# Transformer block step: retention, differential and cross attention, feed-forward

A Trainium2 kernel in Tile, and a series of changes to it. Each change is traced through the code, then its result is given.

The kernel runs one transformer block over 512 prompt tokens and 64 sample tokens (eight samples of eight). Most input projections run as Strassen products in PSUM, and their results go to DRAM tensors such as `qd`, `gd`, `rawd` and the key and value outputs. A loop over eight heads then does retention (`ret_dense`, `ret_head`, and `ret_gate` for heads 0 to 4; a short loop after it gates heads 5 to 7), prompt attention (`diff_prompt`) and one sample's paged attention (`sample_unit`), and the mixed rows feed the output projection, cross attention and feed-forward stages. The tensor engine writes PSUM banks, the vector and scalar engines evacuate them, and DMA queues move data to and from DRAM. Tile pools with tagged slots, and semaphores generated from each tile's accesses, order all of this.

## The inputs

The reference program's inputs, by name, type and shape:

~~~text
x_prompt: float32 [1, 512, 2048]
x_sample: float32 [8, 8, 2048]
cache_k: float32 [1, 80, 128, 8, 128]
cache_v: float32 [1, 80, 128, 8, 128]
state_ret: float32 [1, 8, 8, 128, 128]
cache_mem_k: float32 [1, 8, 256, 4, 128]
cache_mem_v: float32 [1, 8, 256, 4, 128]
page_table: int32 [8, 8]
mem_prompt: float32 [1, 256, 2048]
rel_bias: float32 [32, 8]
norm_pre_mix: float32 [1, 2048]
norm_post_mix: float32 [1, 2048]
norm_pre_x: float32 [1, 2048]
norm_post_x: float32 [1, 2048]
norm_pre_ffn: float32 [1, 2048]
norm_post_ffn: float32 [1, 2048]
norm_mem: float32 [1, 2048]
w_in: float32 [1, 2048, 7168]
w_out: float32 [1, 2048, 2048]
ret_gn: float32 [1, 1024]
diff_gn: float32 [1, 1024]
lam_q1: float32 [1, 64]
lam_k1: float32 [1, 64]
lam_q2: float32 [1, 64]
lam_k2: float32 [1, 64]
w_xq: float32 [1, 2048, 512]
w_xk: float32 [1, 2048, 512]
w_xv: float32 [1, 2048, 512]
w_xo: float32 [1, 512, 2048]
w_gate: float32 [1, 2048, 5632]
w_up: float32 [1, 2048, 5632]
w_down: float32 [1, 5632, 2048]
~~~

## The kernel

This version passes the check below. Parts that the changes do not touch are left out, as marked.

~~~python
import math
from contextlib import ExitStack
from types import SimpleNamespace
import numpy as np
import concourse.bacc as bacc
import concourse.bass as bass
import concourse.tile as tile
from concourse import mybir
from concourse._compat import with_exitstack
from concourse.bass_utils import run_bass_kernel_spmd
from concourse.masks import make_identity
F32 = mybir.dt.float32
F32R = mybir.dt.float32r
I32 = mybir.dt.int32
U32 = mybir.dt.uint32
AF = mybir.ActivationFunctionType
ALU = mybir.AluOpType
AX = mybir.AxisListType
PSUM = bass.MemoryType.PSUM
DRAM = bass.MemoryType.DRAM
P = 128
D = 2048
KT = D // P
TP, NB, TS = 512, 8, 8
NS = NB * TS
T = TP + NS
HN = T // 2
PAST = 1024
NPG = PAST // P
NPHYS = 80
NMEM = 256
XH = 4
DFF = 5632
FT = DFF // P
NFC = 5
EPS = 1e-6
LAM_INIT = 0.8 - 0.6 * math.exp(-0.3 * 0)
NEG = -1e30
BW = 640
GPM, GQM, GPX, GQX, GPF, GQF, GMEM, GRET, GDIF = 0, 16, 32, 48, 64, 80, 96, 112, 120
@with_exitstack
def step_kernel(ctx: ExitStack, tc: tile.TileContext, a: dict, o: dict):
    nc = tc.nc
    V, S, G, TE, SY = nc.vector, nc.scalar, nc.gpsimd, nc.tensor, nc.sync
    def act(out, in_, func, **kw):
        S.activation(out, in_, func, **kw)
    cp = ctx.enter_context(tc.tile_pool(name="cp", bufs=1))
    wp = ctx.enter_context(tc.tile_pool(name="wp", bufs=2))
    tg = ctx.enter_context(tc.tile_pool(name="tg", bufs=5))
    ap_ = ctx.enter_context(tc.tile_pool(name="acts", bufs=1))
    dp = ctx.enter_context(tc.tile_pool(name="dp", bufs=1, space=DRAM))
    ident = cp.tile([P, P], F32, name="ident")
    make_identity(nc, ident)
    ones = cp.tile([P, P], F32, name="ones")
    G.memset(ones, 1.0)
    epst = cp.tile([P, 1], F32, name="epst")
    G.memset(epst, EPS)
    gains = cp.tile([P, 128], F32, name="gains")
    SY.dma_start(gains, a["gains"])
    mixd = dp.tile([KT, P, T], F32, name="mixd")
    x1d = dp.tile([KT, P, T], F32, name="x1d")
    x2d = dp.tile([KT, P, T], F32, name="x2d")
    fd = dp.tile([FT, P, T], F32, name="fd")
    def bank(name):
        return pa.tile([P, 512], F32, tag="a", name=name)
    def t576(name):
        return tg.tile([P, T], F32, tag="t576", name=name)
    def halves(t):
        return t.rearrange("p (h n) -> p h n", h=2)
    def wraw(src, name, n=1024):
        raw = wp.tile([P, 1024], F32, tag="wraw", name=f"wr_{name}", bufs=3)
        SY.dma_start(raw[:, :n], src.rearrange("p a b -> p (a b)") if len(src.shape) == 3 else src)
        return raw[:, :n]
    def wsplit(raw, name, n=1024):
        hi = wp.tile([P, 1024], F32R, tag="whi", name=f"wh_{name}")[:, :n]
        act(hi, raw, AF.Copy)
        lo = wp.tile([P, 1024], F32R, tag="wlo", name=f"wl_{name}")[:, :n]
# ... lines 78 to 80 left out
    def wload(src, name, n=1024):
        return wsplit(wraw(src, name, n), name, n)
# ... lines 83 to 89 left out
    def xhalves(hi, lo):
        return (hi[:, :HN], lo[:, :HN]), (hi[:, HN:], lo[:, HN:])
# ... lines 92 to 96 left out
    def dpair(name):
        t = pd.tile([P, 2, 512], F32, tag="d", name=name)
        outs = [(t[:, 0, :HN], 0), (t[:, 1, :HN], 1)]
        return outs, [(t[:, :, :HN], halves)]
    def apair(name, bk=None):
        t0, t1 = (bk or bank)(name + "a"), (bk or bank)(name + "b")
        outs = [(t0[:, :HN], 0), (t1[:, :HN], 1)]
        return outs, [(t0[:, :HN], lambda t: t[:, :HN]), (t1[:, :HN], lambda t: t[:, HN:T])]
# ... lines 105 to 115 left out
    def gemm_group(src, xs, evacs, name, order, prep, prs=None, pre=None, raw=None):
# ... lines 117 to 134 left out
        for j in range(nb):
            evacs[j](prs[j][1] if raw is None else None)
    def raw_evac(dst, parts, eng=0):
        for i, (ps, vw) in enumerate(parts):
            if i % 2 < eng:
# ... lines 140 to 142 left out
    def bcast_rstd(accs, out, n, width, tag, bk=None, dve=True):
# ... lines 144 to 157 left out
        r = cp.tile([P, 8], F32, tag="rsm", name=f"{tag}_r", bufs=2)
# ... lines 159 to 181 left out
    SL = [f"ac{i}" for i in range(32)] + [f"sx{i}" for i in range(24)]
    spool = {}
    def slot(i, name, dtype=F32):
        pool = ap_ if i < 32 else spool["s2"]
        return pool.tile([P, T], dtype, tag=SL[i], name=name)
    acts = [None] * KT
    def new_act(k, nm):
        hi, lo = slot(k, f"{nm}h{k}", F32R), slot(16 + k, f"{nm}l{k}", F32R)
        acts[k] = xhalves(hi, lo)
        return hi, lo
    NAT = list(range(KT))
    def opslot(op, st):
        return op * 8 + st
    O11, O2H, O2L, OAH, OAL, OBH, OBL = range(7)
    O21, OT2, OT1, OT3, OT4, O22 = range(1, 7)
    SO = [k for st in range(8) for k in (st, st + 8)]
    def hl(t):
        return t[:, :HN], t[:, HN:]
    def strassen_env(fp, fbank):
# ... lines 201 to 204 left out
        def w2(name):
            return fp.tile([P, 1024], F32, tag="wraw2", name=name, bufs=3)
# ... lines 207 to 213 left out
        def put_x(k, y, gain):
# ... lines 215 to 218 left out
            if k < 8:
# ... lines 220 to 222 left out
                p1 = hl(fp.tile([P, T], F32R, tag="b12", name=f"b12_{st}", bufs=2))
# ... lines 224 to 227 left out
        def build_t(st):
            b11, b12 = xgs[st][:, :HN], xgs[st][:, HN:]
            b21, b22 = xgs[st + 8][:, :HN], xgs[st + 8][:, HN:]
            ta = fp.tile([P, T], F32, tag="tt", name=f"ta{st}", bufs=2)
            tb = fp.tile([P, T], F32, tag="tt", name=f"tb{st}", bufs=2)
# ... lines 233 to 238 left out
        def wsplit3(raw, name):
# ... lines 240 to 243 left out
            hi = fp.tile([P, 1024], F32R, tag="whi3", name=f"wh_{name}")
            act(hi, raw, AF.Copy)
            lo = fp.tile([P, 1024], F32R, tag="wlo3", name=f"wl_{name}")
# ... lines 247 to 249 left out
        def strassen(b0, b1, nm):
            def raw2(name, src=None):
                t = w2(f"w2_{name}")
                if src is not None:
                    SY.dma_start(t, src.rearrange("p a b -> p (a b)"))
                return t
            X, Y, Z = fbank(f"X{nm}"), fbank(f"Y{nm}"), fbank(f"Z{nm}")
            def prod(bk, w, op, first):
                for st in range(8):
                    for i, (wx, xi) in enumerate(((0, 0), (0, 1), (1, 0))):
                        TE.matmul(
                            bk[:, :HN],
                            w[wx][:, st, :],
                            ops[op][st][xi],
                            start=first and st == 0 and i == 0,
                            stop=st == 7 and i == 2,
                            skip_group_check=True,
                        )
            def ctmp(name):
                return fp.tile([P, HN], F32, tag="ctmp", name=f"{name}{nm}", bufs=4)
            a11 = wraw(b0[0], f"a11{nm}")
            prod(X, wsplit3(a11, f"p1{nm}"), O11, True)
            p1 = ctmp("p1")
            act(p1, X[:, :HN], AF.Copy)
            yield None
            t0, t1 = t576(f"c0{nm}"), t576(f"c1{nm}")
            a21 = raw2(f"a21{nm}", b1[0])
            a22 = wraw(b1[1], f"a22{nm}")
            s1 = raw2(f"s1{nm}")
            V.tensor_tensor(s1, a21, a22, ALU.add)
            V.tensor_tensor(a21, a11, a21, ALU.subtract)
            V.tensor_tensor(a11, s1, a11, ALU.subtract)
            prod(Y, wsplit3(a11, f"p6{nm}"), OT2, True)
            u2 = ctmp("u2")
            V.tensor_tensor(u2, Y[:, :HN], p1, ALU.add)
            a12 = raw2(f"a12{nm}", b0[1])
            prod(X, wsplit3(a12, f"p2{nm}"), O21, False)
            act(t0[:, :HN], X[:, :HN], AF.Copy)
            V.tensor_tensor(a12, a12, a11, ALU.subtract)
            prod(Y, wsplit3(a21, f"p7{nm}"), OT3, False)
            u3 = ctmp("u3")
            V.tensor_tensor(u3, Y[:, :HN], p1, ALU.add)
            prod(Z, wsplit3(s1, f"p5{nm}"), OT1, True)
            V.tensor_tensor(t1[:, HN:], Z[:, :HN], u3, ALU.add)
            prod(Y, wsplit3(a22, f"p4{nm}"), OT4, False)
            V.tensor_tensor(t1[:, :HN], Y[:, :HN], p1, ALU.add)
            prod(Z, wsplit3(a12, f"p3{nm}"), O22, False)
            V.tensor_tensor(t0[:, HN:], Z[:, :HN], u2, ALU.add)
            yield t0, t1
        return SimpleNamespace(ops=ops, hx=hx, w2=w2, put_x=put_x, build_t=build_t, strassen=strassen)
    with ExitStack() as pha:
        cA = pha.enter_context(tc.tile_pool(name="cA", bufs=1))
        rstd = cA.tile([P, T], F32, name="rstd")
        qd = dp.tile([8, P, T], F32, name="qd")
        gd = dp.tile([8, P, T], F32, name="gd")
        rawd = dp.tile([7, P, T], F32, name="rawd")
        kdec = cA.tile([P, 16], F32, name="kdec")
        bdm = cA.tile([NS, NB], F32, name="bdm")
        ph1 = pha.enter_context(ExitStack())
        spool["s2"] = ph1.enter_context(tc.tile_pool(name="s2a", bufs=1))
        fa = ph1.enter_context(tc.tile_pool(name="fa", bufs=1))
        pf1 = ph1.enter_context(tc.tile_pool(name="pf1", bufs=8, space=PSUM))
        def fb1(name):
            return pf1.tile([P, 512], F32, tag="f", name=name)
        e1 = strassen_env(fa, fb1)
        acc = fa.tile([P, T], F32, name="acc0")
        def prep_x(k):
            xk = t576(f"x{k}")
            SY.dma_start(xk, a["xT"][k])
            e1.put_x(k, xk, gains[:, GPM + k : GPM + k + 1])
            if k == 0:
                act(acc, xk, AF.Square)
            else:
                act(xk, xk, AF.Square)
# ... lines 324 to 339 left out
        lamv = cA.tile([64, 4], F32, name="lamv")
        SY.dma_start(lamv, a["lam"])
        lamp = cA.tile([64, 2], F32, name="lamp")
# ... lines 343 to 345 left out
        lame = cA.tile([P, 2], F32, name="lame")
        act(lame, lps[:, :2], AF.Exp)
        ncoef = cA.tile([P, 2], F32, name="ncoef")
# ... lines 349 to 351 left out
        dgn = cA.tile([P, 8], F32, name="dgn")
# ... lines 353 to 357 left out
        io = cA.tile([P, 1], I32, name="io")
        G.iota(io, pattern=[[0, 1]], base=0, channel_multiplier=1)
        iof = cA.tile([P, 1], F32, name="iof")
        V.tensor_copy(iof, io)
        idx = cA.tile([P, NB * NPG], U32, name="idx")
        V.tensor_scalar(idx, ptf, float(P), iof, ALU.mult, ALU.add)
        rb33 = cA.tile([33, 8], F32, name="rb33")
# ... lines 365 to 368 left out
        biasd = [dp.tile([P, BW], F32, name=f"biasd{h}") for h in range(8)]
        br8d = dp.tile([8, BW], F32, name="br8d")
        def prep_bias():
# ... lines 372 to 378 left out
            for h in range(8):
                SY.dma_start(biasd[h], br8d[h : h + 1, :].to_broadcast([P, BW]))
        rb4 = cA.tile([P, 8], F32, name="rb4")
        SY.dma_start(rb4, a["rel_bias4"])
        msel = cA.tile([P, 2, 16], F32, name="msel")
        SY.dma_start(msel, a["msel"])
        newm = cA.tile([P, 8], F32, name="newm")
# ... lines 386 to 388 left out
        selc = cA.tile([P, 64], F32, name="selc")
        V.scalar_tensor_tensor(selc, selp[:, 64:128], ncoef[:, 1:2], selp[:, 0:64], ALU.mult, ALU.add)
        SY.dma_start(kdec, a["kdec"])
        SY.dma_start(bdm, a["bdm"])
        RAW = {0: 0, 8: 1, 16: 2, 4: 3, 5: 4, 6: 5, 7: 6}
        def gate_out(h, t):
            V.tensor_tensor(t, t, rstd, ALU.mult)
            act(t, t, AF.Silu)
            S.dma_start(gd[h], t)
        def fin_in(b, t):
            h = b % 8
            if b >= 48 or 40 <= b < 48:
                V.tensor_tensor(t, t, rstd, ALU.mult)
                S.dma_start(o["vT" if b >= 48 else "kT"][h], t)
            elif b >= 32:
                V.scalar_tensor_tensor(t, t, 0.125, rstd, ALU.mult, ALU.mult)
                S.dma_start(qd[h], t)
            elif b >= 24:
                gate_out(h, t)
            else:
                S.dma_start(rawd[RAW[b]], t)
        units = [(32 + h, 40 + h) for h in range(8)] + [(48 + 2 * i, 49 + 2 * i) for i in range(4)]
        units += [(25, 26), (27, 28), (4, 5), (6, 7)]
        for n, (b0, b1) in enumerate(units):
            steps = e1.strassen(a["w_in"][b0], a["w_in"][b1], f"in{n}")
            next(steps)
            if n == 0:
                bcast_rstd(acc, rstd, D, T, "rs0", fb1, dve=False)
                gate_out(0, inr[3])
            ts = next(steps)
            if n == 1:
                prep_bias()
# ... lines 421 to 423 left out
        pda = pha.enter_context(tc.tile_pool(name="pda", bufs=3, space=PSUM))
        paa = pha.enter_context(tc.tile_pool(name="paa", bufs=3, space=PSUM))
        pua = pha.enter_context(tc.tile_pool(name="pua", bufs=1, space=PSUM))
        pra = pha.enter_context(tc.tile_pool(name="pra", bufs=1, space=PSUM))
        def bank_a(name):
            return paa.tile([P, 512], F32, tag="a", name=name)
        def rbank(name):
            return pra.tile([P, 512], F32, tag="r", name=name)
        def half_block(src, xs, evac, name, order=NAT):
            ps = [None, None]
            ws = []
            for c in range(2):
                ws = wload(src[order[8 * c] // 8], f"{name}_{c}")
                for h in range(2):
                    if c == 0:
                        ps[h] = pda.tile([P, 512], F32, tag="d", name=f"{name}_{h}")
                    for i in range(8):
                        k = order[8 * c + i]
                        w = (ws[0][:, k % 8, :], ws[1][:, k % 8, :])
                        mm3([(ps[h][:, :HN], h)], w, xs[k], c == 0 and i == 0, c == 1 and i == 7)
            evac([(ps[0][:, :HN], lambda t: t[:, :HN]), (ps[1][:, :HN], lambda t: t[:, HN:T])])
        tA = pha.enter_context(tc.tile_pool(name="tA", bufs=2))
        def t512(name):
            return tA.tile([P, 512], F32, tag="t512", name=name, bufs=6)
        def r512(name):
            return tA.tile([P, 512], F32, tag="r512", name=name, bufs=4)
        def rsmall(name, w=2):
            return tA.tile([P, 8], F32, tag="smallr", name=name, bufs=2)[:, :w]
        def small(name, w=2):
            return tA.tile([P, 8], F32, tag="small", name=name, bufs=8)[:, :w]
        def kvt(name, w=1024):
            return tA.tile([P, 1024], F32, tag="kv", name=name, bufs=4)[:, :w]
# ... lines 456 to 462 left out
        qts = tA.tile([P, 8, NS], F32, name="qts", bufs=1)
        kts = tA.tile([P, 8, NS], F32, name="kts", bufs=1)
        vts = tA.tile([NS, 8, P], F32, name="vts", bufs=1)
        msb = tA.tile([P, 8, NS], F32, name="msb", bufs=1)
        def evac_mul(dst, parts, src):
            for ps, vw in parts:
                V.tensor_tensor(vw(dst), ps, vw(src), ALU.mult)
        def prep_samples():
            for h in range(8):
                SY.dma_start(qts[:, h, :], qd[h][:, TP:])
                SY.dma_start(kts[:, h, :], o["kT"][h][:, TP:])
            for g in range(2):
                pvs = sbank(f"vns{g}")
                for hh in range(4):
                    h = 4 * g + hh
                    SY.dma_start(msb[:, h, :], o["vT"][h][:, TP:])
                    TE.transpose(pvs[:NS, hh * P : (hh + 1) * P], msb[:, h, :], ident)
                V.tensor_copy(vts[:, 4 * g : 4 * g + 4, :].rearrange("p h v -> p (h v)"), pvs[:NS])
# ... lines 481 to 485 left out
        def prep_sample_bias():
            near = tA.tile([P, 512], F32, name="near", bufs=1)
            wt = tA.tile([P, 120], F32, name="wt", bufs=1)
            G.memset(wt, NEG)
            p0, p1 = bank_a("sb0"), bank_a("sb1")
            for i in range(2):
                ohs = kvt(f"ohs{i}", 520)
                SY.dma_start(ohs, a["oh_s"][i])
                lt = tA.tile([P, 8, 16], F32, tag="lt", name=f"lt{i}", bufs=1)
                V.tensor_tensor(
                    lt,
                    rb4.unsqueeze(2).to_broadcast([P, 8, 16]),
                    msel[:, i : i + 1, :].to_broadcast([P, 8, 16]),
                    ALU.mult,
                )
                ltf = lt.rearrange("p h c -> p (h c)")
                TE.matmul(p0, ltf, ohs[:, :512], start=i == 0, stop=i == 1)
                TE.matmul(p1[:, :8], ltf, ohs[:, 512:520], start=i == 0, stop=i == 1)
            V.tensor_copy(near, p0)
            V.tensor_tensor(wt[:, 56:64], p1[:, :8], newm, ALU.add)
            return near, wt
# ... lines 507 to 515 left out
        def to_cols(on, nm, bk=None):
# ... lines 517 to 519 left out
            return pt
        def norm_store(on, ss, dst, gcol, nm):
            norm_rows(on, on, ss)
            pt = to_cols(on, nm)
# ... lines 524 to 526 left out
        def diff_prompt(h):
            q, k, v = (tA.tile([P, TP], F32, tag=f"p{c}", name=f"p{c}{h}", bufs=1) for c in "qkv")
            SY.dma_start(q, qd[h][:, :TP])
            SY.dma_start(k, o["kT"][h][:, :TP])
            SY.dma_start(v, o["vT"][h][:, :TP])
            g, hh = h // 4, h % 4
            tb = load_bias(h)
            pv = bank_a(f"vn{h}")
            for i in range(4):
                TE.transpose(pv[:, i * P : (i + 1) * P], v[:, i * P : (i + 1) * P], ident)
            vn = t512(f"vn{h}")
            V.tensor_copy(vn, pv)
            on = t512(f"on{h}")
            ss = small(f"ss{h}", 4)
            for qb in range(4):
                nk = P * (qb + 1)
                mx, nmx, sm, cf = (small(f"{n}{h}_{qb}") for n in ("mx", "nm", "sm", "cf"))
                pr = []
                for m in range(2):
                    ps = bank_a(f"s{h}_{qb}_{m}")
                    rows = slice(64 * m, 64 * m + 64)
                    TE.matmul(ps[:, :nk], q[rows, qb * P : (qb + 1) * P], k[rows, :nk], start=True, stop=True)
                    st = t512(f"p{h}_{qb}_{m}")
                    V.tensor_tensor_reduce(
                        st[:, :nk], ps[:, :nk], tb[:, 512 - nk :], 1.0, -3e38, ALU.add, ALU.max, mx[:, m : m + 1]
                    )
                    pr.append(st)
                V.tensor_scalar(nmx, mx, -1.0, None, ALU.mult)
                for m in range(2):
                    act(
                        pr[m][:, :nk], pr[m][:, :nk], AF.Exp, bias=nmx[:, m : m + 1], accum_out=sm[:, m : m + 1]
                    )
                V.reciprocal(cf, sm)
                V.tensor_tensor(cf, cf, ncoef, ALU.mult)
                V.tensor_scalar(pr[0][:, :nk], pr[0][:, :nk], cf[:, 0:1], None, ALU.mult)
                V.scalar_tensor_tensor(
                    pr[0][:, :nk], pr[1][:, :nk], cf[:, 1:2], pr[0][:, :nk], ALU.mult, ALU.add
                )
                pt = bank_a(f"at{h}_{qb}")
                for i in range(qb + 1):
                    TE.transpose(pt[:, i * P : (i + 1) * P], pr[0][:, i * P : (i + 1) * P], ident)
                at = t512(f"at{h}_{qb}")
                act(at[:, :nk], pt[:, :nk], AF.Copy)
                po = bank_a(f"po{h}_{qb}")
                for i in range(qb + 1):
                    TE.matmul(
                        po[:, :P], at[:, i * P : (i + 1) * P], vn[:, i * P : (i + 1) * P], start=i == 0, stop=i == qb
                    )
                V.tensor_copy(on[:, qb * P : (qb + 1) * P], po[:, :P])
                sq = tA.tile([P, P], F32, tag="ssq", name=f"sq{h}_{qb}", bufs=1)
                act(sq, po[:, :P], AF.Square, accum_out=ss[:, qb : qb + 1])
            norm_store(on, ss, mixd[8 + h][:, :TP], dgn[:, h : h + 1], f"d{h}")
        def kv_load(src, pg, name):
            t = kvt(name)
            G.indirect_dma_start(t, None, src, bass.IndirectOffsetOnAxis(ap=idx[:, pg : pg + 1], axis=0))
            return t
        def sbank(name):
            return pua.tile([P, 512], F32, tag="u", name=name)
        def ssmall(name, w=2):
            return tA.tile([P, 8], F32, tag="smallu", name=name, bufs=8)[:, :w]
        def sample_unit(b):
            nm = f"u{b}"
            near, wt = sbias
            pr = tA.tile([P, PAST + NS], F32, tag="sp", name=f"p{nm}", bufs=1)
            mx = ssmall(f"mx{nm}", 3)
            qz = tA.tile([P, 4, 48], F32, tag="qz", name=f"qz{nm}", bufs=2)
# ... lines 593 to 597 left out
            def qcols(h):
                return qz[:, h // 2, 16 * (h % 2) : 16 * (h % 2) + 32]
# ... lines 600 to 619 left out
            for e in range(2):
                for hp in range(4):
                    h = 2 * hp + e
                    TE.matmul(
# ... lines 624 to 627 left out
                        stop=e == 1,
                        skip_group_check=True,
                    )
            V.tensor_tensor_reduce(
# ... lines 632 to 635 left out
                -3e38,
                ALU.add,
                ALU.max,
                mx[:, 2:3],
            )
            nmx, sm, cs = ssmall(f"nm{nm}", 1), ssmall(f"sm{nm}", 1), tA.tile([P, 64], F32, tag="cs", name=f"cs{nm}")
            V.tensor_reduce(nmx, mx, AX.X, ALU.max, negate=True)
            act(pr, pr, AF.Exp, bias=nmx, accum_out=sm)
            V.reciprocal(sm, sm)
            V.tensor_scalar(cs, selc, sm, None, ALU.mult)
            pt = sbank(f"at{nm}")
            ptn = sbank(f"atn{nm}")
            for i in range(8):
                TE.matmul(pt[:, i * 64 : (i + 1) * 64], pr[:, i * P : (i + 1) * P], cs, start=True, stop=True)
            TE.matmul(ptn[:NS, :64], pr[:, PAST:], cs, start=True, stop=True)
            at = tA.tile([P, 9 * 64 + 24], F32, tag="sat", name=f"at{nm}", bufs=1)
            G.memset(at[:, 512:], 0.0)
            V.tensor_copy(at[:, :512], pt)
            V.tensor_copy(at[:NS, 512:576], ptn[:NS, :64])
            po = sbank(f"o{nm}")
            def ov(i, w, vals):
                for hp in range(4):
                    c0 = i * 64 + hp * 16
                    TE.matmul(
                        po[32 * hp : 32 * hp + 32, : 2 * P],
                        w[:, c0 : c0 + 32],
                        vals[:, 2 * hp * P : 2 * (hp + 1) * P],
                        start=i == 0,
                        stop=i == 8,
                        skip_group_check=True,
                    )
# ... lines 667 to 669 left out
            sq = tA.tile([P, P], F32, tag="ssq2", name=f"sq{nm}", bufs=1)
            rs = ssmall(f"rs{nm}", 2)
            for e in range(2):
                act(sq, po[:, e * P : (e + 1) * P], AF.Square, accum_out=rs[:, e : e + 1])
            act(rs, rs, AF.Sqrt, scale=1.0 / P, bias=epst)
            V.reciprocal(rs, rs)
            ob = tA.tile([P, 2, P], F32, tag="ob", name=f"ob{nm}", bufs=1)
            V.tensor_tensor(
                ob,
                po[:, : 2 * P].rearrange("p (b v) -> p b v", b=2),
                rs.unsqueeze(2).to_broadcast([P, 2, P]),
                ALU.mult,
            )
            pt2 = sbank(f"ot{nm}")
            for e in range(2):
                TE.transpose(pt2[:, e * P : (e + 1) * P], ob[:, e, :], ident)
            for e in range(2):
                V.tensor_tensor(
                    msb[:, e::2, b * 8 : b * 8 + 8],
                    pt2[:, e * P : (e + 1) * P].rearrange("p (h t) -> p h t", h=4)[:, :, 8 * e : 8 * e + 8],
                    dgn[:, e::2].unsqueeze(2).to_broadcast([P, 4, 8]),
                    ALU.mult,
                )
            if b == NB - 1:
                for h in range(8):
                    S.dma_start(mixd[8 + h][:, TP:], msb[:, h, :])
        NGA = 5
        omd = dp.tile([7 - NGA, P, T], F32, name="omd")
        rot = [None, None]
        def prep_ret():
            rt = tA.tile([P, 2 * T], F32, name="rot", bufs=1)
            rot[0], rot[1] = rt[:, :T], rt[:, T:]
            SY.dma_start(rot[0], a["rotc"])
            SY.dma_start(rot[1], a["rots"])
            V.tensor_tensor(rot[0], rot[0], rstd, ALU.mult)
            V.tensor_tensor(rot[1], rot[1], rstd, ALU.mult)
        def ev_rot(dst, nm):
            def f(parts):
                t1 = t576(f"rt_{nm}")
                for ps, vw in parts:
                    V.tensor_tensor(vw(dst), ps, vw(rot[0]), ALU.mult)
                    V.tensor_tensor(vw(t1)[0:64], ps[64:128], vw(rot[1])[64:128], ALU.mult)
                    V.tensor_tensor(vw(t1)[64:128], ps[0:64], vw(rot[1])[0:64], ALU.mult)
                G.tensor_tensor(dst, dst, t1, ALU.add)
            return f
        def ret_dense(h):
            q = tA.tile([P, T], F32, tag="q", name=f"rq{h}")
            k = tA.tile([P, T], F32, tag="k", name=f"rk{h}")
            v = tA.tile([P, T], F32, tag="v", name=f"rv{h}", bufs=1)
            def block(b, ev, nm):
                if b in RAW:
                    t = t576(f"l{nm}")
                    SY.dma_start(t, rawd[RAW[b]])
                    ev([(t, lambda x: x)])
                else:
                    half_block(a["w_in"][b], acts, ev, nm, NAT if b != 1 else NAT[8:] + NAT[:8])
            block(h, ev_rot(q, f"q{h}"), f"rq{h}")
            block(8 + h, ev_rot(k, f"k{h}"), f"rk{h}")
            block(16 + h, lambda parts: evac_mul(v, parts, rstd), f"rv{h}")
            return q, k, v
        def ret_head(h, q, k, v):
            gam = 1.0 - 2.0 ** (-5.0 - h)
            cd, g8 = gam**128, gam**8
            rc = tA.tile([P, 384], F32, tag="rc", name=f"rc{h}", bufs=1)
            SY.dma_start(rc, a["retc"][h])
            s0 = tA.tile([P, NB, P], F32, tag="s0", name=f"s0_{h}", bufs=1)
            SY.dma_start(s0, a["state"][h])
            pk, pv = rbank(f"rkn{h}"), rbank(f"rvn{h}")
            for i in range(4):
                TE.transpose(pk[:, i * P : (i + 1) * P], k[:, i * P : (i + 1) * P], ident)
                TE.transpose(pv[:, i * P : (i + 1) * P], v[:, i * P : (i + 1) * P], ident)
            kn, vn = r512(f"rkn{h}"), r512(f"rvn{h}")
            V.tensor_scalar(kn, pk, kdec[:, h : h + 1], None, ALU.mult)
            act(vn, pv, AF.Copy)
            pss = rbank(f"rsn{h}")
            TE.transpose(pss[:NS, 0:P], k[:, TP:], ident)
            TE.transpose(pss[:NS, P : 2 * P], v[:, TP:], ident)
            TE.matmul(pss[:NS, 256:320], k[:, TP:], q[:, TP:], start=True, stop=True)
            kns = tA.tile([NS, P], F32, tag="kns", name=f"kns{h}", bufs=1)
            vns = tA.tile([NS, P], F32, tag="vns", name=f"vns{h}", bufs=1)
            V.tensor_scalar(kns, pss[:NS, 0:P], kdec[:NS, 8 + h : 9 + h], None, ALU.mult)
            V.tensor_copy(vns, pss[:NS, P : 2 * P])
            scs = tA.tile([NS, NS], F32, tag="scs", name=f"scs{h}", bufs=1)
            V.tensor_tensor(scs, pss[:NS, 256:320], rc[:NS, 256:320], ALU.mult)
            pc = rbank(f"rsc{h}")
            for i in range(4):
                cs = slice(i * P, (i + 1) * P)
                TE.matmul(pc[:, cs], k[:, cs], q[:, cs], start=True, stop=True)
            sc = r512(f"rsc{h}")
            V.tensor_tensor(
                sc.rearrange("p (c j) -> p c j", c=4),
                pc.rearrange("p (c j) -> p c j", c=4),
                rc[:, 0:128].unsqueeze(1).to_broadcast([P, 4, P]),
                ALU.mult,
            )
            qd = t576(f"qd{h}")
            G.tensor_tensor(
                qd[:, :TP].rearrange("p (c j) -> p c j", c=4),
# ... lines 768 to 789 left out
            for i in range(4):
                cs = slice(i * P, (i + 1) * P)
                TE.matmul(po[:, cs], sc[:, cs], vn[:, cs], start=True, stop=i == 0)
                if i > 0:
                    TE.matmul(po[:, cs], qd[:, cs], st[:, (i - 1) * P : i * P], start=False, stop=True)
            ss = rsmall(f"rss{h}", 4)
            on = r512(f"ron{h}")
            for i in range(4):
                sq = tA.tile([P, P], F32, tag="ssqr", name=f"rsq{h}_{i}", bufs=1)
                act(sq, po[:, i * P : (i + 1) * P], AF.Square, accum_out=ss[:, i : i + 1])
            norm_rows(on, po, ss)
            gcol = gains[:, GRET + h : GRET + h + 1]
            pt = to_cols(on, f"r{h}", rbank)
            om = t576(f"rom{h}")
            act(om[:, :TP], pt, AF.Copy, scale=gcol)
            pos = rbank(f"ros{h}")
            TE.matmul(pos[:, :NS], vns, scs, start=True, stop=False)
            for b in range(NB):
                TE.matmul(
                    pos[:, 8 * b : 8 * b + 8],
                    s0[:, b, :],
                    qd[:, TP + 8 * b : TP + 8 * b + 8],
                    start=False,
                    stop=b == NB - 1,
                )
            sq = tA.tile([P, P], F32, tag="ssqr", name=f"rsqs{h}", bufs=1)
            act(sq[:, :NS], pos[:, :NS], AF.Square)
            rs = tA.tile([P, NS], F32, tag="rs64", name=f"rs64_{h}", bufs=1)
            bcast_rstd(sq[:, :NS], rs, P, NS, f"hr{h}", lambda n, it=iter((pos[:, 128:256], pos[:, 256:384])): next(it))
            V.scalar_tensor_tensor(om[:, TP:], pos[:, :NS], gcol, rs, ALU.mult, ALU.mult)
            for i in range(2):
                vbd = tA.tile([NS, 4, P], F32, tag="vbd", name=f"vbd{h}_{i}", bufs=1)
                V.tensor_tensor(
                    vbd,
                    vns.unsqueeze(1).to_broadcast([NS, 4, P]),
                    bdm[:, 4 * i : 4 * i + 4].unsqueeze(2).to_broadcast([NS, 4, P]),
                    ALU.mult,
                )
                pu = rbank(f"ru{h}_{i}")
                TE.matmul(pu, kns, vbd, start=True, stop=True)
                s0v = s0[:, 4 * i : 4 * i + 4, :].rearrange("p b v -> p (b v)")
                V.scalar_tensor_tensor(s0v, s0v, g8, pu, ALU.mult, ALU.add)
            S.dma_start(o["rets"][h], s0)
            return om
        def ret_gate(h, om):
            gt = t576(f"rg{h}")
            if h < NGA:
                SY.dma_start(gt, gd[h])
            else:
                def ev(parts):
                    evac_mul(gt, parts, rstd)
                    act(gt, gt, AF.Silu)
                half_block(a["w_in"][24 + h], acts, ev, f"rg{h}")
                if h < 7:
                    om = t576(f"rol{h}")
                    SY.dma_start(om, omd[h - NGA])
            V.tensor_tensor(gt, gt, om, ALU.mult)
            if h == 7:
                hi, lo = new_act(7, "mx")
                split(hi, lo, gt)
            else:
                S.dma_start(mixd[h], gt)
        prep_ret()
        for h in range(8):
            r = ret_dense(h)
            diff_prompt(h)
            if h == 0:
                prep_samples()
                sbias = prep_sample_bias()
            sample_unit(h)
            om = ret_head(h, *r)
            if h < NGA:
                ret_gate(h, om)
            elif h < 7:
                S.dma_start(omd[h - NGA], om)
        for h in range(NGA, 8):
            ret_gate(h, om)
    pctx = ctx.enter_context(ExitStack())
    pd = pctx.enter_context(tc.tile_pool(name="pd", bufs=2, space=PSUM))
    pa = pctx.enter_context(tc.tile_pool(name="pa", bufs=3, space=PSUM))
    pu_ = pctx.enter_context(tc.tile_pool(name="pu", bufs=1, space=PSUM))
    bctx = ctx.enter_context(ExitStack())
    m0 = ctx.enter_context(ExitStack())
    m0p = m0.enter_context(tc.tile_pool(name="m0", bufs=1))
    yctx = ExitStack()
    yp = yctx.enter_context(tc.tile_pool(name="yp", bufs=1))
# ... lines 876 to 883 left out
    def post_evac(dst, acc, g0):
        def mk(j):
            def f(parts):
                y = dst(j)
                sq = acc if j == 0 else t576(f"psq{g0}_{j}")
# ... lines 889 to 896 left out
    acc1 = yp.tile([P, T], F32, name="acc1")
    acc2 = m0p.tile([P, T], F32, name="acc2")
    rsb = yp.tile([P, T], F32, name="rsb")
    xr = [yp.tile([P, T], F32, tag=f"xr{k}", name=f"xr{k}") for k in range(KT)]
    mk = post_evac(lambda j: xr[j], acc1, GQM)
    gemm_group(a["w_out_g"], acts, [mk(j) for j in range(2)], "wo0", korder, prep_mix)
    mp = yctx.enter_context(tc.tile_pool(name="mp", bufs=1))
    macc = mp.tile([P, NMEM], F32, name="macc")
    mrs = mp.tile([P, NMEM], F32, name="mrs")
    mact = []
    def prep_mem():
        for k in range(KT):
            mt = t576(f"mt{k}")
            SY.dma_start(mt[:, :NMEM], a["memT"][k])
            mhl = mp.tile([P, 2, NMEM], F32R, name=f"mhl{k}")
# ... lines 912 to 919 left out
    def mem_block(j):
        po = pd.tile([P, 2, 512], F32, tag="d", name=f"mem{j}")[:, 0, :NMEM]
        for kh in range(2):
            ws = wload(a["w_mem"][j, kh], f"mem{j}_{kh}")
            for k8 in range(8):
                k = kh * 8 + k8
                mm3([(po, 0)], (ws[0][:, k8, :], ws[1][:, k8, :]), mact[k], k == 0, k == KT - 1)
        t = m0p.tile([P, NMEM], F32, tag=f"mk{j}" if j < 4 else "mvt", name=f"mkv{j}")
        V.tensor_tensor(t, po, mrs, ALU.mult)
        S.dma_start(o["memT"][j], t)
        if j < 4:
            mkT.append(t)
        else:
            pv = bank(f"mvt{j}")
            for i in range(2):
                TE.transpose(pv[:, i * P : (i + 1) * P], t[:, i * P : (i + 1) * P], ident)
            vn = m0p.tile([P, NMEM], F32, name=f"mvn{j}")
            act(vn, pv[:, :NMEM], AF.Copy)
            mvn.append(vn)
# ... lines 939 to 966 left out
    rsx = m0p.tile([P, T], F32, name="rsx")
    xqs = m0p.tile([P, XH, NS + 24], F32, name="xqs")
    G.memset(xqs[:, :, NS:], 0.0)
    xq = [None] * XH
    u0 = pu_.tile([P, 512], F32, tag="u", name="xq_u")
# ... lines 972 to 981 left out
    def ev_xq_raw(h):
        def f(_):
            V.tensor_tensor(xq[h], xq[h], rsx, ALU.mult)
            V.tensor_copy(xqs[:, h, :NS], xq[h][:, TP:])
        return f
    gemm_group(
        a["w_xq_g"],
        acts,
        [ev_xq_raw(h) for h in range(XH)],
        "xq",
        NAT,
        prep_b1,
        prs=xprs,
        pre=lambda: bcast_rstd(acc2, rsx, D, T, "rsx"),
        raw=xq,
    )
    ctl = [opslot(op, st) for st in (0, 1, 2, 3, 6, 7) for op in range(4)]
    cti = [0, 0]
    def cl(name):
        i = cti[0]
        cti[0] += 1
        if i < KT:
            return yp.tile([P, T], F32, tag=f"xr{i}", name=name)[:, :512]
        return slot(ctl[i % len(ctl)], name)[:, :512]
    def ct(name):
        i = ctl[(cti[1] + 16) % len(ctl)]
        cti[1] += 1
        return slot(i, name)[:, :512]
    oact, oxs = [], []
    for h in range(XH):
        hi = slot(opslot(h, 4), f"oh{h}", F32R)
        lo = slot(opslot(h, 5), f"ol{h}", F32R)
        oact.append((hi, lo))
        oxs.append(xhalves(hi, lo))
    xos = m0p.tile([P, XH, NS], F32, name="xos")
    SC = 128.0**-0.5
    def small2(name, w):
        return m0p.tile([P, 8], F32, tag="sm2", name=name, bufs=8)[:, :w]
    def softmax_rows(ps, pr, n, nm):
        nmx, sm = small2(f"m{nm}", n), small2(f"z{nm}", n)
        V.tensor_reduce(nmx, ps, AX.X, ALU.max, negate=True)
        V.tensor_scalar(nmx, nmx, SC, None, ALU.mult)
        for j in range(n):
            act(pr[j], ps[:, j, :], AF.Exp, scale=SC, bias=nmx[:, j : j + 1], accum_out=sm[:, j : j + 1])
        V.reciprocal(sm, sm)
        return sm
    def cross_sample(b0):
# ... lines 1029 to 1042 left out
        ps = pu_.tile([P, 512], F32, tag="u", name=f"xss{b0}")
# ... lines 1044 to 1083 left out
    def cross_prompt(h):
        ps = pd.tile([P, 2, 512], F32, tag="d", name=f"xs{h}")
        for qb in range(4):
            TE.matmul(
                ps[:, qb // 2, (qb % 2) * NMEM : (qb % 2 + 1) * NMEM],
                xq[h][:, qb * P : (qb + 1) * P],
                mkT[h],
                start=True,
                stop=True,
            )
        psv = ps.rearrange("p a (b k) -> p (a b) k", b=2)
        prs = [ct(f"xp{h}_{i}") for i in range(2)]
        sm = softmax_rows(psv, [prs[j // 2][:, (j % 2) * NMEM : (j % 2 + 1) * NMEM] for j in range(4)], 4, f"p{h}")
        pt = [bank(f"xt{h}_{k}") for k in range(2)]
        for i in range(2):
            prv = prs[i].rearrange("p (j k) -> p j k", j=2)
            V.tensor_tensor(
                prv, prv, sm[:, 2 * i : 2 * i + 2].unsqueeze(2).to_broadcast([P, 2, NMEM]), ALU.mult
            )
            for j in range(2):
                for k in range(2):
                    qb = 2 * i + j
                    TE.transpose(
                        pt[k][:, qb * P : (qb + 1) * P], prs[i][:, j * NMEM + k * P : j * NMEM + (k + 1) * P], ident
                    )
        pts = [ct(f"xpt{h}_{k}") for k in range(2)]
        act(pts[0], pt[0], AF.Copy)
        V.tensor_copy(pts[1], pt[1])
        po = bank(f"xo{h}")
        for k in range(2):
            TE.matmul(po, mvn[h][:, k * P : (k + 1) * P], pts[k], start=k == 0, stop=k == 1)
        split(oact[h][0][:, :TP], oact[h][1][:, :TP], po)
    cross_sample(0)
    cross_sample(2)
    mem_block(4)
    mem_block(5)
    cross_prompt(0)
    cross_sample(4)
    cross_prompt(1)
# ... lines 1123 to 1126 left out
    cross_prompt(3)
    dsq = m0p.tile([P, 1], F32, name="dsq")
    act(dsq, epst, AF.Sqrt)
    for h in range(XH):
        split(oact[h][0][:, TP:], oact[h][1][:, TP:], xos[:, h, :])
    yctx.close()
    m0.close()
    spool["s2"] = ctx.enter_context(tc.tile_pool(name="s2", bufs=1))
    fp = ctx.enter_context(tc.tile_pool(name="fp", bufs=1))
    acc3 = fp.tile([P, T], F32, name="acc3")
    acc4 = fp.tile([P, T], F32, name="acc4")
    rsf = fp.tile([P, T], F32, name="rsf")
    def w2(name):
        return fp.tile([P, 1024], F32, tag="wraw2", name=name, bufs=3)
# ... lines 1141 to 1146 left out
    def ydst(j):
        yx[j] = slot(yslot[j], f"yx{j}") if j in yslot else w2(f"yx{j}")[:, :T]
        return yx[j]
# ... lines 1150 to 1159 left out
    pf = ctx.enter_context(tc.tile_pool(name="pf", bufs=8, space=PSUM))
    def fbank(name):
        return pf.tile([P, 512], F32, tag="f", name=name)
# ... lines 1163 to 1179 left out
    def ev_gate(i):
        def f(_):
            V.tensor_tensor(gut[2 * i], gut[2 * i], rsf, ALU.mult)
            act(gut[2 * i], gut[2 * i], AF.Silu)
        return f
# ... lines 1185 to 1222 left out
    ORD = [O11, OAH, OAL, OBH, OBL, O2H, O2L]
# ... lines 1224 to 1263 left out
    SPL = 320
    cols = [slice(0, SPL), slice(SPL, T)]
    held = iter(sfree[:16])
    def w2r(name):
        return fp.tile([P, 1024], F32R, tag="wraw2", name=name, bufs=3)
    def last_w(l):
# ... lines 1270 to 1281 left out
        elif l == 1:
            hi, lo = w2r("wh_dl1"), fp.tile([P, 1024], F32R, tag="wlo3", name="wl_dl1")
        elif l == 7:
            hi = fp.tile([P, 1024], F32R, tag="whi3", name="wh_dl7")
            lo = None
        else:
            hi = wp.tile([P, 1024], F32R, tag="whi", name=f"wh_dl{l}")
            lo = wp.tile([P, 1024], F32R, tag="wlo", name=f"wl_dl{l}")
# ... lines 1290 to 1332 left out
def _consts():
# ... lines 1334 to 1382 left out
    c["newm"] = np.where(cc[None, :] <= (r % 8)[:, None], f4(0), f4(NEG)).astype(f4)
    sel = np.zeros((128, 128), f4)
    for hh in range(4):
        for bb in range(2):
            for m in range(2):
                for t in range(8):
                    sel[32 * hh + 16 * bb + 8 * m + t, 64 * m + 16 * hh + 8 * bb + t] = 1.0
    c["selp"] = sel
    return c
def _wblocks(w, rows=8):
    k, n = w.shape
    return np.ascontiguousarray(
        w.reshape(k // (rows * P), rows, P, n // P, P).transpose(3, 0, 2, 1, 4)
    )
def _wgroup(ws, order):
    w = np.stack([v.reshape(KT, P, P)[order] for v in ws])
    nb = len(ws)
    return np.ascontiguousarray(
        w.reshape(nb, KT // 2, 2, P, P).transpose(1, 3, 0, 2, 4).reshape(KT // 2, P, nb * 2, P)
    )
def kernel(**inp):
    n = {k: np.asarray(v) for k, v in inp.items()}
    perm = np.concatenate([np.arange(0, 128, 2), np.arange(1, 128, 2)])
    A = {}
# ... lines 1407 to 1418 left out
    A["rel_bias4"] = np.tile(n["rel_bias"], (4, 1))
# ... lines 1420 to 1466 left out
    aps = {k: nc.dram_tensor(k, v.shape, mybir.dt.from_np(v.dtype), kind="ExternalInput").ap() for k, v in A.items()}
    ops = {k: nc.dram_tensor("o_" + k, s, F32, kind="ExternalOutput").ap() for k, s in outs.items()}
# ... lines 1469 to 1471 left out
    R = {k: np.asarray(res["o_" + k]) for k in outs}
# ... lines 1473 to 1493 left out
~~~

## The check

Each version is built for the chip and then run in the instruction-level simulator with its race detector on. The run must end, and the outputs must be finite and agree with the reference within bounds. A version can fail by a data race (a PSUM bank conflict among them), a semaphore race, a deadlock, NaN or inf, wrong values, a read of memory that it has not written, or a refusal by the build. The simulator fills memory that was never written with NaN and refuses most reads of bytes that still belong to an earlier tile. Tile gives a tile its slot at its first write; tiles of one tag take their slots in the order in which the code first writes them, while other ready work may be reordered; a deadlock over slots is found when the kernel is built.

## Change 1, to the kernel above

~~~diff
--- before.py
+++ after.py
@@ -1386,7 +1386,7 @@
         for bb in range(2):
             for m in range(2):
                 for t in range(8):
-                    sel[32 * hh + 16 * bb + 8 * m + t, 64 * m + 16 * hh + 8 * bb + t] = 1.0
+                    sel[32 * hh + 16 * bb + 8 * m + t, 64 * m + 32 * bb + 8 * hh + t] = 1.0
     c["selp"] = sel
     return c
 def _wblocks(w, rows=8):
~~~

The change renumbers the columns of the host-built `selp` constant so that the `e` half selects a 32-column block and the head pair an 8-column group inside it. Two things are to be checked: whether the slices that `ov` takes at `c0 = i * 64 + hp * 16` match that column order, and whether the `msb` evacuation reads each head's rows at `8 * e` from where they land.

`selc` folds the two 64-column halves of `selp`, and every 64-column chunk of `at` inherits its column order through `cs`. With `64 * m + 32 * bb + 8 * hh + t`, columns 0 to 31 hold heads 0, 2, 4, 6 in groups of eight, and columns 32 to 63 hold heads 1, 3, 5, 7. `ov` still begins at `c0 = i * 64 + hp * 16`, so its first sixteen columns are heads 0 and 2 for `hp` 0, 4 and 6 for 1, 1 and 3 for 2, 5 and 7 for 3. They meet `vals[:, 2 * hp * P : 2 * (hp + 1) * P]`, the values of heads `2 * hp` and `2 * hp + 1`.

Row `32 * hp + r` of `po` comes from column `16 * hp + r`, and the evacuation takes eight rows from `32 * hp + 8 * e` of half `e` as head `2 * hp + e`. For head 1 that is head 2's weights over head 1's values; for head 2 it is head 4's weights. Only heads 0 and 7 meet their own weights. Six heads pass wrong rows through `msb` into `mixd[8 + h][:, TP:]`, so the sample tokens come out wrong.

Verdict: it gives wrong values.

Result: the version gave wrong values.

~~~text
output 0 (1, 512, 2048): relative error 6.861e-06 (under 2e-2 is asked for); farthest at (0, 86, 1851): -1.0934045314788818 for -1.0934958457946777
output 1 (8, 8, 2048): relative error 6.315e-01 (under 2e-2 is asked for); farthest at (6, 1, 3): -2.3957252502441406 for 3.211272716522217
output 2 (1, 1, 512, 8, 128): relative error 2.781e-06 (under 2e-2 is asked for); farthest at (0, 0, 386, 4, 1): 3.933487892150879 for 3.9335169792175293
output 3 (1, 1, 512, 8, 128): relative error 2.766e-06 (under 2e-2 is asked for); farthest at (0, 0, 14, 1, 87): -3.8928921222686768 for -3.892920970916748
output 4 (1, 1, 8, 128, 128): relative error 5.216e-06 (under 2e-2 is asked for); farthest at (0, 0, 7, 57, 90): 7.270140647888184 for 7.270186424255371
[cut]
~~~

## Change 2, to the kernel above

~~~diff
--- before.py
+++ after.py
@@ -390,7 +390,7 @@
         V.scalar_tensor_tensor(selc, selp[:, 64:128], ncoef[:, 1:2], selp[:, 0:64], ALU.mult, ALU.add)
         SY.dma_start(kdec, a["kdec"])
         SY.dma_start(bdm, a["bdm"])
-        RAW = {0: 0, 8: 1, 16: 2, 4: 3, 5: 4, 6: 5, 7: 6}
+        RAW = {0: 0, 8: 1, 16: 2, 1: 3, 9: 4, 17: 5, 2: 6}
         def gate_out(h, t):
             V.tensor_tensor(t, t, rstd, ALU.mult)
             act(t, t, AF.Silu)
@@ -408,7 +408,7 @@
             else:
                 S.dma_start(rawd[RAW[b]], t)
         units = [(32 + h, 40 + h) for h in range(8)] + [(48 + 2 * i, 49 + 2 * i) for i in range(4)]
-        units += [(25, 26), (27, 28), (4, 5), (6, 7)]
+        units += [(25, 26), (27, 28), (1, 9), (17, 2)]
         for n, (b0, b1) in enumerate(units):
             steps = e1.strassen(a["w_in"][b0], a["w_in"][b1], f"in{n}")
             next(steps)
@@ -654,16 +654,18 @@
             V.tensor_copy(at[:NS, 512:576], ptn[:NS, :64])
             po = sbank(f"o{nm}")
             def ov(i, w, vals):
-                for hp in range(4):
-                    c0 = i * 64 + hp * 16
-                    TE.matmul(
-                        po[32 * hp : 32 * hp + 32, : 2 * P],
-                        w[:, c0 : c0 + 32],
-                        vals[:, 2 * hp * P : 2 * (hp + 1) * P],
-                        start=i == 0,
-                        stop=i == 8,
-                        skip_group_check=True,
-                    )
+                for e in range(2):
+                    for hp in range(4):
+                        h = 2 * hp + e
+                        c0 = i * 64 + e * 32 + hp * 8
+                        TE.matmul(
+                            po[32 * hp : 32 * hp + 32, e * P : (e + 1) * P],
+                            w[:, c0 : c0 + 32],
+                            vals[:, h * P : (h + 1) * P],
+                            start=i == 0,
+                            stop=i == 8,
+                            skip_group_check=True,
+                        )
             for i in range(8):
                 ov(i, at, kv_load(a["cv"], b * NPG + i, f"v{nm}_{i}"))
             ov(8, at[:NS], vts.rearrange("p h v -> p (h v)"))
@@ -683,13 +685,12 @@
             pt2 = sbank(f"ot{nm}")
             for e in range(2):
                 TE.transpose(pt2[:, e * P : (e + 1) * P], ob[:, e, :], ident)
-            for e in range(2):
-                V.tensor_tensor(
-                    msb[:, e::2, b * 8 : b * 8 + 8],
-                    pt2[:, e * P : (e + 1) * P].rearrange("p (h t) -> p h t", h=4)[:, :, 8 * e : 8 * e + 8],
-                    dgn[:, e::2].unsqueeze(2).to_broadcast([P, 4, 8]),
-                    ALU.mult,
-                )
+            V.tensor_tensor(
+                msb[:, :, b * 8 : b * 8 + 8].rearrange("p (h e) t -> p e h t", e=2),
+                pt2[:, : 2 * P].rearrange("p (e h t) -> p e h t", e=2, h=4)[:, :, :, 0:8],
+                dgn.rearrange("p (h e) -> p e h", e=2).unsqueeze(3).to_broadcast([P, 2, 4, 8]),
+                ALU.mult,
+            )
             if b == NB - 1:
                 for h in range(8):
                     S.dma_start(mixd[8 + h][:, TP:], msb[:, h, :])
@@ -722,7 +723,7 @@
                     SY.dma_start(t, rawd[RAW[b]])
                     ev([(t, lambda x: x)])
                 else:
-                    half_block(a["w_in"][b], acts, ev, nm, NAT if b != 1 else NAT[8:] + NAT[:8])
+                    half_block(a["w_in"][b], acts, ev, nm, NAT if b != 10 else NAT[8:] + NAT[:8])
             block(h, ev_rot(q, f"q{h}"), f"rq{h}")
             block(8 + h, ev_rot(k, f"k{h}"), f"rk{h}")
             block(16 + h, lambda parts: evac_mul(v, parts, rstd), f"rv{h}")
@@ -850,12 +851,11 @@
             else:
                 S.dma_start(mixd[h], gt)
         prep_ret()
+        prep_samples()
+        sbias = prep_sample_bias()
         for h in range(8):
             r = ret_dense(h)
             diff_prompt(h)
-            if h == 0:
-                prep_samples()
-                sbias = prep_sample_bias()
             sample_unit(h)
             om = ret_head(h, *r)
             if h < NGA:
@@ -1386,7 +1386,7 @@
         for bb in range(2):
             for m in range(2):
                 for t in range(8):
-                    sel[32 * hh + 16 * bb + 8 * m + t, 64 * m + 16 * hh + 8 * bb + t] = 1.0
+                    sel[32 * hh + 16 * bb + 8 * m + t, 64 * m + 32 * bb + 8 * hh + t] = 1.0
     c["selp"] = sel
     return c
 def _wblocks(w, rows=8):
~~~

The change stores different raw blocks, multiplies sample values one head at a time, reorders `selp` and the `msb` evacuation to match, and prepares the samples before the head loop. Two things are to be checked: whether `selp`, `c0` and the `msb` view agree on each head's columns, and whether each `e` half of `po` keeps its partial sum when the other half's group opens in the same bank.

The new `selp` puts pair `hh`, half `bb` at column `32 * bb + 8 * hh`. `c0 = i * 64 + e * 32 + hp * 8` starts there, so rows `32 * hp` to `32 * hp + 7` of half `e` hold head `2 * hp + e` over its own `vals`. The transposes move them to column `128 * e + 32 * hp + t`, which `[:, :, :, 0:8]` picks, and `msb` and `dgn` are both viewed as `(h e)`. The last window ends at 512 + 32 + 24 + 32 = 600, the width of `at`. The three layouts agree.

At `i` = 0 four `e` = 0 matmuls with `start=True` come first, then four `e` = 1 ones with `start=True`. Both halves of a given `hp` share one bank and one 32-partition quadrant. The Trainium skill's page "PSUM — Partial Sum Buffer" says such a start clears the written bits over the whole 2 KiB bank on that quadrant. At `i` = 1 the `e` = 0 matmul therefore finds its bits clear and overwrites page 0's product. Even heads lose 128 of 1024 past positions, and no error is raised.

Verdict: it gives wrong values.

Result: the version gave wrong values.

~~~text
output 0 (1, 512, 2048): relative error 6.688e-06 (under 2e-2 is asked for); farthest at (0, 86, 1319): 1.1233892440795898 for 1.1234791278839111
output 1 (8, 8, 2048): relative error 1.569e-01 (under 2e-2 is asked for); farthest at (4, 5, 812): -0.4837000370025635 for 1.0914642810821533
output 2 (1, 1, 512, 8, 128): relative error 2.697e-06 (under 2e-2 is asked for); farthest at (0, 0, 460, 7, 104): -3.847031354904175 for -3.8470582962036133
output 3 (1, 1, 512, 8, 128): relative error 2.680e-06 (under 2e-2 is asked for); farthest at (0, 0, 348, 0, 66): -4.381105422973633 for -4.381131649017334
output 4 (1, 1, 8, 128, 128): relative error 5.141e-06 (under 2e-2 is asked for); farthest at (0, 0, 7, 57, 90): 7.270140647888184 for 7.270188331604004
[cut]
~~~

## Change 3, to the kernel above

~~~diff
--- before.py
+++ after.py
@@ -390,7 +390,7 @@
         V.scalar_tensor_tensor(selc, selp[:, 64:128], ncoef[:, 1:2], selp[:, 0:64], ALU.mult, ALU.add)
         SY.dma_start(kdec, a["kdec"])
         SY.dma_start(bdm, a["bdm"])
-        RAW = {0: 0, 8: 1, 16: 2, 4: 3, 5: 4, 6: 5, 7: 6}
+        RAW = {0: 0, 8: 1, 16: 2, 1: 3, 9: 4, 17: 5, 2: 6}
         def gate_out(h, t):
             V.tensor_tensor(t, t, rstd, ALU.mult)
             act(t, t, AF.Silu)
@@ -408,7 +408,7 @@
             else:
                 S.dma_start(rawd[RAW[b]], t)
         units = [(32 + h, 40 + h) for h in range(8)] + [(48 + 2 * i, 49 + 2 * i) for i in range(4)]
-        units += [(25, 26), (27, 28), (4, 5), (6, 7)]
+        units += [(25, 26), (27, 28), (1, 9), (17, 2)]
         for n, (b0, b1) in enumerate(units):
             steps = e1.strassen(a["w_in"][b0], a["w_in"][b1], f"in{n}")
             next(steps)
@@ -654,16 +654,18 @@
             V.tensor_copy(at[:NS, 512:576], ptn[:NS, :64])
             po = sbank(f"o{nm}")
             def ov(i, w, vals):
-                for hp in range(4):
-                    c0 = i * 64 + hp * 16
-                    TE.matmul(
-                        po[32 * hp : 32 * hp + 32, : 2 * P],
-                        w[:, c0 : c0 + 32],
-                        vals[:, 2 * hp * P : 2 * (hp + 1) * P],
-                        start=i == 0,
-                        stop=i == 8,
-                        skip_group_check=True,
-                    )
+                for e in range(2):
+                    for hp in range(4):
+                        h = 2 * hp + e
+                        c0 = i * 64 + e * 32 + hp * 8
+                        TE.matmul(
+                            po[32 * hp : 32 * hp + 32, e * P : (e + 1) * P],
+                            w[:, c0 : c0 + 32],
+                            vals[:, h * P : (h + 1) * P],
+                            start=i == 0,
+                            stop=i == 8,
+                            skip_group_check=True,
+                        )
             for i in range(8):
                 ov(i, at, kv_load(a["cv"], b * NPG + i, f"v{nm}_{i}"))
             ov(8, at[:NS], vts.rearrange("p h v -> p (h v)"))
@@ -683,13 +685,12 @@
             pt2 = sbank(f"ot{nm}")
             for e in range(2):
                 TE.transpose(pt2[:, e * P : (e + 1) * P], ob[:, e, :], ident)
-            for e in range(2):
-                V.tensor_tensor(
-                    msb[:, e::2, b * 8 : b * 8 + 8],
-                    pt2[:, e * P : (e + 1) * P].rearrange("p (h t) -> p h t", h=4)[:, :, 8 * e : 8 * e + 8],
-                    dgn[:, e::2].unsqueeze(2).to_broadcast([P, 4, 8]),
-                    ALU.mult,
-                )
+            V.tensor_tensor(
+                msb[:, :, b * 8 : b * 8 + 8].rearrange("p (h e) t -> p e h t", e=2),
+                pt2[:, : 2 * P].rearrange("p (e h t) -> p e h t", e=2, h=4)[:, :, :, 0:8],
+                dgn.rearrange("p (h e) -> p e h", e=2).unsqueeze(3).to_broadcast([P, 2, 4, 8]),
+                ALU.mult,
+            )
             if b == NB - 1:
                 for h in range(8):
                     S.dma_start(mixd[8 + h][:, TP:], msb[:, h, :])
@@ -850,12 +851,11 @@
             else:
                 S.dma_start(mixd[h], gt)
         prep_ret()
+        prep_samples()
+        sbias = prep_sample_bias()
         for h in range(8):
             r = ret_dense(h)
             diff_prompt(h)
-            if h == 0:
-                prep_samples()
-                sbias = prep_sample_bias()
             sample_unit(h)
             om = ret_head(h, *r)
             if h < NGA:
@@ -1386,7 +1386,7 @@
         for bb in range(2):
             for m in range(2):
                 for t in range(8):
-                    sel[32 * hh + 16 * bb + 8 * m + t, 64 * m + 16 * hh + 8 * bb + t] = 1.0
+                    sel[32 * hh + 16 * bb + 8 * m + t, 64 * m + 32 * bb + 8 * hh + t] = 1.0
     c["selp"] = sel
     return c
 def _wblocks(w, rows=8):
~~~

The change stores different raw blocks, splits `ov` into one matmul per head with matching `selp` and `msb` layouts, and moves sample preparation ahead of the loop, leaving `half_block`'s order rule alone. Two things are to be checked: whether both `e` groups in `po` accumulate all nine contributions despite sharing bank and partitions, and whether `prep_samples` and `prep_sample_bias` find their inputs and slots ready before `ret_dense(0)`.

`po` is one `[P, 512]` F32 bank, and for each `hp` columns 0 to 127 (`e` = 0) and 128 to 255 (`e` = 1) lie on the same 32 partitions. `ov(0, ...)` issues `start=True` for all four `e` = 0 pieces and then for all four `e` = 1 pieces. By the Trainium skill's PSUM page a start clears written bits across the bank on its quadrant and leaves the data; a later matmul without start overwrites wherever the bit is clear. So `ov(1, ...)` replaces the `e` = 0 partial sum, and `ov(2, ...)` to `ov(8, ...)` add to that. Odd heads sum nine contributions, even heads eight: page 0 is missing.

`units` holds blocks 32 to 55, which `fin_in` sends to `qd`, `o["kT"]` and `o["vT"]` before the head phase. `prep_samples` uses the single `sbank` slot twice, each freed by its `V.tensor_copy`. `prep_sample_bias` takes two of three `bank_a` slots, two of four `kvt` slots and `lt` in turn. Nothing there needs `ret_dense(0)`, so the early preparation holds. The sample rows of heads 0, 2, 4 and 6 are wrong.

Verdict: it gives wrong values.

Result: the version gave wrong values.

~~~text
output 0 (1, 512, 2048): relative error 6.688e-06 (under 2e-2 is asked for); farthest at (0, 86, 1851): -1.0934044122695923 for -1.0934950113296509
output 1 (8, 8, 2048): relative error 1.569e-01 (under 2e-2 is asked for); farthest at (4, 5, 812): -0.4837004542350769 for 1.0914642810821533
output 2 (1, 1, 512, 8, 128): relative error 2.697e-06 (under 2e-2 is asked for); farthest at (0, 0, 460, 7, 104): -3.847031354904175 for -3.8470582962036133
output 3 (1, 1, 512, 8, 128): relative error 2.680e-06 (under 2e-2 is asked for); farthest at (0, 0, 348, 0, 66): -4.381105422973633 for -4.381131649017334
output 4 (1, 1, 8, 128, 128): relative error 5.141e-06 (under 2e-2 is asked for); farthest at (0, 0, 7, 57, 90): 7.270140647888184 for 7.270188331604004
[cut]
~~~

## Change 4, to the kernel above

~~~diff
--- before.py
+++ after.py
@@ -833,16 +833,7 @@
             return om
         def ret_gate(h, om):
             gt = t576(f"rg{h}")
-            if h < NGA:
-                SY.dma_start(gt, gd[h])
-            else:
-                def ev(parts):
-                    evac_mul(gt, parts, rstd)
-                    act(gt, gt, AF.Silu)
-                half_block(a["w_in"][24 + h], acts, ev, f"rg{h}")
-                if h < 7:
-                    om = t576(f"rol{h}")
-                    SY.dma_start(om, omd[h - NGA])
+            SY.dma_start(gt, gd[h])
             V.tensor_tensor(gt, gt, om, ALU.mult)
             if h == 7:
                 hi, lo = new_act(7, "mx")
@@ -850,6 +841,8 @@
             else:
                 S.dma_start(mixd[h], gt)
         prep_ret()
+        prep_samples()
+        sbias = prep_sample_bias()
         for h in range(8):
             r = ret_dense(h)
             diff_prompt(h)
~~~

The change makes `ret_gate` always load its gate from `gd` and multiply by the `om` passed in, and adds a call of `prep_samples` and `prep_sample_bias` before the head loop. Two things are to be checked: whether `gd[h]` has been written for every `h` that `ret_gate` loads, and whether the `om` passed in the final loop over `range(NGA, 8)` is that head's own.

`gate_out` ends in `S.dma_start(gd[h], t)`. It is called as `gate_out(0, inr[3])`, and from `fin_in` for blocks 24 to 31, with `h = b % 8`. The gate blocks listed in `units` are 25, 26, 27 and 28, so rows 0 to 4 of `gd` are filled, which matches `NGA = 5`. Gates 5 to 7 were made inside `ret_gate` by `half_block(a["w_in"][24 + h], ...)`, and the change deletes that. `SY.dma_start(gt, gd[h])` now runs for `h` = 5 too, and reads a 128 by 576 row that still holds the fill of unwritten memory: every element is NaN.

After the head loop `om` names what `ret_head(7, ...)` returned, and `for h in range(NGA, 8)` passes that one tile three times. The removed reload from `omd[h - NGA]` gave heads 5 and 6 their own rows; now both would be multiplied by head 7's. This second fault comes later, since the load of `gt` precedes `V.tensor_tensor(gt, gt, om, ALU.mult)`.

Verdict: it produces NaN or inf.

Result: the version produced NaN or inf.

~~~text
NonfiniteError: gd_89 has 73728 nan elements, 100%
~~~

## Change 5, to the kernel above

~~~diff
--- before.py
+++ after.py
@@ -638,7 +638,7 @@
                 ALU.max,
                 mx[:, 2:3],
             )
-            nmx, sm, cs = ssmall(f"nm{nm}", 1), ssmall(f"sm{nm}", 1), tA.tile([P, 64], F32, tag="cs", name=f"cs{nm}")
+            nmx, sm, cs = ssmall(f"nm{nm}", 1), ssmall(f"sm{nm}", 1), tA.tile([P, 64], F32, tag="cs", name=f"cs{nm}", bufs=1)
             V.tensor_reduce(nmx, mx, AX.X, ALU.max, negate=True)
             act(pr, pr, AF.Exp, bias=nmx, accum_out=sm)
             V.reciprocal(sm, sm)
@@ -696,6 +696,8 @@
         NGA = 5
         omd = dp.tile([7 - NGA, P, T], F32, name="omd")
         rot = [None, None]
+        scz = tA.tile([NS, NB, 32], F32, name="scz", bufs=1)
+        G.memset(scz, 0.0)
         def prep_ret():
             rt = tA.tile([P, 2 * T], F32, name="rot", bufs=1)
             rot[0], rot[1] = rt[:, :T], rt[:, T:]
@@ -749,8 +751,12 @@
             vns = tA.tile([NS, P], F32, tag="vns", name=f"vns{h}", bufs=1)
             V.tensor_scalar(kns, pss[:NS, 0:P], kdec[:NS, 8 + h : 9 + h], None, ALU.mult)
             V.tensor_copy(vns, pss[:NS, P : 2 * P])
-            scs = tA.tile([NS, NS], F32, tag="scs", name=f"scs{h}", bufs=1)
-            V.tensor_tensor(scs, pss[:NS, 256:320], rc[:NS, 256:320], ALU.mult)
+            V.tensor_tensor(
+                scz[:, :, 24:32],
+                pss[:NS, 256:320].rearrange("p (b t) -> p b t", b=NB),
+                rc[:NS, 256:320].rearrange("p (b t) -> p b t", b=NB),
+                ALU.mult,
+            )
             pc = rbank(f"rsc{h}")
             for i in range(4):
                 cs = slice(i * P, (i + 1) * P)
@@ -803,20 +809,48 @@
             om = t576(f"rom{h}")
             act(om[:, :TP], pt, AF.Copy, scale=gcol)
             pos = rbank(f"ros{h}")
-            TE.matmul(pos[:, :NS], vns, scs, start=True, stop=False)
-            for b in range(NB):
+            for g in range(2):
+                pg = pos[:, g * P : (g + 1) * P]
                 TE.matmul(
-                    pos[:, 8 * b : 8 * b + 8],
-                    s0[:, b, :],
-                    qd[:, TP + 8 * b : TP + 8 * b + 8],
-                    start=False,
-                    stop=b == NB - 1,
+                    pg,
+                    scz[:, 4 * g : 4 * g + 4, :].rearrange("p b c -> p (b c)"),
+                    vns,
+                    start=True,
+                    stop=False,
+                    skip_group_check=True,
                 )
-            sq = tA.tile([P, P], F32, tag="ssqr", name=f"rsqs{h}", bufs=1)
-            act(sq[:, :NS], pos[:, :NS], AF.Square)
-            rs = tA.tile([P, NS], F32, tag="rs64", name=f"rs64_{h}", bufs=1)
-            bcast_rstd(sq[:, :NS], rs, P, NS, f"hr{h}", lambda n, it=iter((pos[:, 128:256], pos[:, 256:384])): next(it))
-            V.scalar_tensor_tensor(om[:, TP:], pos[:, :NS], gcol, rs, ALU.mult, ALU.mult)
+                for j in range(4):
+                    c0 = TP + 8 * (4 * g + j) - 24
+                    TE.matmul(
+                        pg[32 * j : 32 * j + 32],
+                        qd[:, c0 : c0 + 32],
+                        s0[:, 4 * g + j, :],
+                        start=False,
+                        stop=True,
+                        skip_group_check=True,
+                    )
+            rs = rsmall(f"rs{h}", 2)
+            for g in range(2):
+                sq = tA.tile([P, P], F32, tag="ssqr", name=f"rsqs{h}_{g}", bufs=1)
+                act(sq, pos[:, g * P : (g + 1) * P], AF.Square, accum_out=rs[:, g : g + 1])
+            act(rs, rs, AF.Sqrt, scale=1.0 / P, bias=epst)
+            V.reciprocal(rs, rs)
+            ob = r512(f"rob{h}")[:, : 2 * P]
+            V.tensor_tensor(
+                ob.rearrange("p (g v) -> p g v", g=2),
+                pos[:, : 2 * P].rearrange("p (g v) -> p g v", g=2),
+                rs.unsqueeze(2).to_broadcast([P, 2, P]),
+                ALU.mult,
+            )
+            pt2 = rbank(f"rot{h}")
+            for g in range(2):
+                TE.transpose(pt2[:, g * P : (g + 1) * P], ob[:, g * P : (g + 1) * P], ident)
+            act(
+                om[:, TP:].rearrange("p (b t) -> p b t", b=NB),
+                pt2[:, : 2 * P].rearrange("p (b c) -> p b c", b=NB)[:, :, 24:32],
+                AF.Copy,
+                scale=gcol,
+            )
             for i in range(2):
                 vbd = tA.tile([NS, 4, P], F32, tag="vbd", name=f"vbd{h}_{i}", bufs=1)
                 V.tensor_tensor(
~~~

The change computes the retention sample output with tokens on partitions, using zero-padded `scz` and 32-column `qd` windows, then normalises by row and transposes back into `om`. Two things are to be checked: whether columns 24 to 31 of each `scz` block, `qd` window and `pt2` block name the same sample's tokens, and whether each `pg` group's sums are complete before the next `start=True` in `pos`.

Sample `b`'s masked scores go to `scz[:, :, 24:32]`, while columns 0 to 23 keep the zeros of `G.memset(scz, 0.0)`. Sample `4 * g + j` thus lands on rows `32 * j + 24` to `32 * j + 31` of `pg`. Its `qd` window starts at `TP + 8 * (4 * g + j) - 24`, so window columns 24 to 31 are the sample's own eight tokens; all windows lie in 488 to 575, inside `T` = 576. The transpose turns row `32 * j + 24 + t` into column `24 + t` of `pt2` block `4 * g + j`, copied to `om` column `TP + 8 * b + t`. All three name the same tokens. The other 24 rows are finite, `epst` keeps their `rs` finite, and they are not copied.

Each `pg` takes one 128-row `start=True` matmul and four `start=False` ones, one per quadrant. All five of `g` = 0 precede the start of `g` = 1. By the Trainium skill's PSUM page that start clears bits, not data, and no later matmul adds to columns 0 to 127. Both sums are complete when `AF.Square` reads them.

Verdict: it passes the check.

Result: the version passed the check.
